# A change to a kernel

A Trainium2 kernel in Tile. Each change is traced through the code before it is run; then its result is given, and at the end why.

## The inputs

From the reference program:

~~~python
D_MODEL = 1024
BATCH = 1
SEQ = 1024
DEPTH = 2
CTX_LEN = 256
GRID_W = 64
ROPE_THETA = 10000.0
EPS = 1e-6
BLOCK = 128
HEAD_DIM = 64
D_MIX = D_MODEL
MLA_HEADS = 4
MLA_NOPE = 64
MLA_ROPE = 32
MLA_V = 64
MLA_Q_RANK = 256
MLA_KV_RANK = 128
GQA_HEADS = 4
GQA_KV_HEADS = 2
SWA_HEADS = 4
SWA_KV_HEADS = 2
WINDOW = 128
SSD_HEADS = 4
SSD_HEAD_DIM = 64
SSD_GROUPS = 2
SSD_STATE = 128
SSD_CONV = 5
SSD_CHUNK = 128
SSD_INNER = SSD_HEADS * SSD_HEAD_DIM
SSD_CONV_DIM = SSD_INNER + 2 * SSD_GROUPS * SSD_STATE
A_WIDTHS = (MLA_Q_RANK, MLA_KV_RANK, MLA_ROPE, MLA_HEADS * MLA_V)
B_WIDTHS = (GQA_HEADS * HEAD_DIM, GQA_KV_HEADS * HEAD_DIM, GQA_KV_HEADS * HEAD_DIM, GQA_HEADS * HEAD_DIM)
C_WIDTHS = (SWA_HEADS * HEAD_DIM, SWA_KV_HEADS * HEAD_DIM, SWA_KV_HEADS * HEAD_DIM, SWA_HEADS * HEAD_DIM)
D_WIDTHS = (SSD_INNER, SSD_CONV_DIM, 2 * SSD_HEADS)
IN_WIDTHS = A_WIDTHS + B_WIDTHS + C_WIDTHS + D_WIDTHS
IN_COLS = sum(IN_WIDTHS)
~~~

The reference program's inputs, by name, type and shape:

~~~text
x: float32 [1, 1024, 1024]
c: float32 [1, 1024]
ctx: float32 [1, 256, 1024]
c_ctx: float32 [1024]
norm_w: float32 [2, 1024]
w_mod: float32 [2, 1024, 3072]
b_mod: float32 [2, 3072]
w_in: float32 [2, 1024, 3240]
mla_q_norm: float32 [2, 256]
mla_kv_norm: float32 [2, 128]
mla_w_q_up: float32 [2, 256, 384]
mla_w_kv_up: float32 [2, 128, 512]
gqa_q_norm: float32 [2, 64]
gqa_k_norm: float32 [2, 64]
swa_sink: float32 [2, 4]
ssd_conv_w: float32 [2, 5, 768]
ssd_conv_b: float32 [2, 768]
ssd_a_log: float32 [2, 2, 4]
ssd_dt_bias: float32 [2, 2, 4]
ssd_d: float32 [2, 4]
ssd_norm_w: float32 [2, 256]
w_out: float32 [2, 1024, 1024]
final_norm_w: float32 [1024]
~~~

## The kernel

This version passes the check below. Parts that the changes do not touch are left out, as marked.

~~~python
from contextlib import ExitStack
import numpy as np
import concourse.bass as bass
import concourse.tile as tile
from concourse import mybir
from concourse._compat import with_exitstack
F32 = mybir.dt.float32
F32R = mybir.dt.float32r
AF = mybir.ActivationFunctionType
ALU = mybir.AluOpType
AX = mybir.AxisListType
PSUM = bass.MemoryType.PSUM
DRAM = bass.MemoryType.DRAM
P = 128
DM = 1024
NCTX = 256
NLAT = 1024
NT = NCTX + NLAT
NTILE = NT // P
NSLOT = 35
LEAD = 2
RD = 2
RD2 = 0
BATCH = 2
N_LATE = 3
AFTER = 3
X_AT = 0
FETCH_AT = ((0, 0), (0, 2))
FIRST = ((0, 0), (0, 1), (0, 2), (1, 0), (1, 1), (1, 2))
POOL_FM = (13, 14, 15, 16, 17, 10)
POOL_TM = ()
UP_RATE = {17: 2, 18: 2, 19: 2}
SCALE_V = True
AHEAD = 1
SIDE0, SIDE1 = 2, 7
MAKE_AT = (1, 0)
THIRD = 3
TA_V = (0,)
EPS = 1e-6
CON_W = 2232
GROUPS = [(0, 256), (256, 512), (768, 512)]
MLA_SCALE = 96.0 ** -0.5
HEAD_SCALE = 0.125
PC_BMOD, PC_NW, PC_QN, PC_KVN, PC_CW, PC_CB, PC_SN, PC_N = 0, 24, 32, 34, 35, 65, 71, 73
PR_DTB, PR_AL, PR_SINK, PR_SKIP, PR_GQ, PR_GK, PR_N = 0, 8, 16, 20, 24, 88, 152
FM_CQ, FM_CKV, FM_KRDT, FM_GATE, FM_Z, FM_X, FM_B, FM_C, FM_N = 0, 2, 3, 4, 10, 12, 14, 16, 18
@with_exitstack
def hybrid_block(ctx, tc, x, ctxt, c_t, w_fm, w_tm, w_mod, b_gate, p_col, p_row, w_qu, w_kvu, w_out,
                 fnw, consts, rope_tm, rope_fm, out, dbg=None):
    nc = tc.nc
    DEPTH = w_fm.shape[0]
    cp = ctx.enter_context(tc.tile_pool(name="cp", bufs=1))
    sp = ctx.enter_context(tc.tile_pool(name="sp", bufs=1))
    tp = ctx.enter_context(tc.tile_pool(name="tp", bufs=1))
    dp = ctx.enter_context(tc.tile_pool(name="dp", bufs=1, space=DRAM))
    pp = ctx.enter_context(tc.tile_pool(name="pp", bufs=1, space=PSUM))
    mm = nc.tensor.matmul
    free_slots = list(range(NSLOT))
    class Slot:
        def __init__(self, shape, dt, name):
            assert free_slots, f"no slot left for {name}"
            self.i = free_slots.pop(0)
            self.t = sp.tile(shape, dt, tag=f"s{self.i}", name=name)
        def free(self):
            free_slots.append(self.i)
    class Tok:
        def __init__(self, cx, lat):
            self.cx, self.lat = cx, lat
        def __call__(self, lo, n, p0=0, p1=P):
            if lo < NCTX:
                return self.cx[p0:p1, lo:lo + n]
            return self.lat[p0:p1, lo - NCTX:lo - NCTX + n]
        def tile(self, t, p0=0, p1=P):
            return self(t * P, P, p0, p1)
    def toks(names, dt, with_ctx=True):
        out_, slots = [], []
        pack = None
        for i, nm in enumerate(names):
            if with_ctx and i % 4 == 0:
                pack = Slot([P, 4, NCTX], dt, nm + "_cx")
                slots.append(pack)
            lat = Slot([P, NLAT], dt, nm)
            slots.append(lat)
            out_.append(Tok(pack.t[:, i % 4, :] if with_ctx else None, lat.t))
        return out_, slots
    def free_all(slots):
        for s in slots:
            s.free()
    def small(shape, name, tag, bufs=2, dt=F32):
        return tp.tile(shape, dt, tag=tag, bufs=bufs, name=name)
    def ring(tag, bufs, cols):
        def f(shape=(P, cols), dt=F32, name=tag):
            return tp.tile(list(shape), dt, tag=tag, bufs=bufs, name=name)
        return f
    tm, ac, bg = ring("tm", 8, 512), ring("ac", 3, 1024), ring("bg", 6, 1024)
    PS_BUFS = {"MX": 3, "S2": 3, "ACC": 2, "TR": 2}
    def ps(tag, name=None):
        return pp.tile([P, 512], F32, tag=tag, bufs=PS_BUFS[tag], name=name or f"ps_{tag}")
    def mm3(o, lh, ll, rh, rl, first, last):
        mm(o, lhsT=lh, rhs=rh, start=first, stop=False)
        mm(o, lhsT=ll, rhs=rh, start=False, stop=False)
        return mm(o, lhsT=lh, rhs=rl, start=False, stop=last)
    def f32(ap):
        return ap.bitcast(F32)
    con = cp.tile([P, CON_W], F32, name="con")
    con_at = [0]
    s80 = cp.tile([P, 7, 80], F32, name="s80")
    def const(shape):
        n = int(np.prod(shape[1:]))
        v = con[:, con_at[0]:con_at[0] + n]
        con_at[0] += n
        assert con_at[0] <= CON_W
        return v if len(shape) == 2 else v.rearrange("p (a b) -> p a b", a=shape[1])
    base = const([P, 4 * P])
    nc.sync.dma_start(out=base, in_=consts[:, 0:4 * P])
    ident, tri_u, tri_l, ones = [base[:, i * P:(i + 1) * P] for i in range(4)]
    rtm, cs = const([P, 8, 96]), const([P, 8, 32])
    mask_f = bg(name="mask_f")
    nc.sync.dma_start(out=mask_f[:, 0:5 * P], in_=consts[:, 4 * P:])
    mask_r = cp.tile([P, 6 * P], F32R, name="mask_r")
    nc.vector.tensor_copy(mask_r[:, 0:5 * P], mask_f[:, 0:5 * P])
    nc.vector.tensor_copy(mask_r[:, 5 * P:6 * P], ident)
    ident_r = mask_r[:, 5 * P:6 * P]
    st_r = [mask_r[:, 3 * P:4 * P], mask_r[:, 4 * P:5 * P]]
    mhalf = const([P, 16])
    nc.vector.memset(mhalf, -0.5)
    nc.vector.memset(cs, 0.0)
    c_raw = const([P, 8, 2])
    nc.sync.dma_start(out=c_raw, in_=c_t)
    c_th = const([P, 8, 2])
    nc.scalar.activation(out=c_th, in_=c_raw, func=AF.Tanh, scale=0.5)
    nc.vector.scalar_tensor_tensor(out=c_th, in0=c_th, scalar=1.0, in1=c_raw, op0=ALU.add, op1=ALU.mult)
    nc.vector.tensor_scalar(out=cs[:, :, 0:2], in0=c_th, scalar1=0.5, scalar2=None, op0=ALU.mult)
    d_q = [dp.tile([P, 2, 2, NT], F32, name=f"d_q{i}") for i in range(2)]
    d_k = [dp.tile([P, 2, NT], F32, name=f"d_k{i}") for i in range(2)]
    d_v = [dp.tile([NT, P], F32, name=f"d_v{i}") for i in range(2)]
    d_c = [dp.tile([P, 2, NT], F32, name=f"d_c{i}") for i in range(3)]
    d_qa = [dp.tile([96, 2, NT], F32, name=f"d_qa{i}") for i in range(4)]
    d_ka = [dp.tile([P, 2, NT], F32, name=f"d_ka{i}") for i in range(2)]
    d_va = [dp.tile([P, NT], F32, name=f"d_va{i}") for i in range(2)]
    d_kr = dp.tile([32, 2, NT], F32, name="d_kr")
    d_gate = [dp.tile([P, NT], F32, name=f"d_gate{i}") for i in range(8)]
    d_xbc = [dp.tile([P, NT], F32, name=f"d_xbc{i}") for i in range(6)]
    d_xbt = [dp.tile([P, NT], F32, name=f"d_xbt{i}") for i in range(4)]
    d_gr = [dp.tile([2, DM], F32, name=f"d_gr{i}") for i in range(DEPTH)]
    d_rs = [dp.tile([8, P], F32, name=f"d_rs{i}") for i in range(4)]
    n_unit = [0]
    d_rms = [dp.tile([NTILE, P], F32, name=f"d_rms{i}") for i in range(3)]
    n_rms = [0]
    d_x = dp.tile([NT, DM], F32, name="d_x")
    pcol, prow, modt = {}, {}, {}
    def load_params(L):
        pcol[L] = const([P, PC_N])
        nc.sync.dma_start(out=pcol[L], in_=p_col[L])
        prow[L] = const([P, PR_N])
        nc.sync.dma_start(out=prow[L], in_=p_row[L])
    def load_tok(t, src, with_ctx=True):
        if with_ctx:
            nc.sync.dma_start(out=t.cx, in_=src[:, 0:NCTX])
        nc.sync.dma_start(out=t.lat, in_=src[:, NCTX:NT])
    def mod_steps(L):
        st = {}
# ... lines 163 to 183 left out
        def take(kind, i):
            w = st.pop((kind, i)) if (kind, i) in st else load((kind, i))
            if i < (3 if kind == "g" else 15) and (L > 0 or kind == "g"):
                st[kind, i + 1] = load((kind, i + 1))
            return w
        def step_a(i):
# ... lines 190 to 193 left out
            for j in range(4):
                mm(st["a"][32 * j:32 * j + 32, 0:256], lhsT=cs[:, 2 * i4 + j // 2, :], rhs=w[j], start=(i4 == 0), stop=(i4 == 3))
            if i4 == 3:
                row = tm(name="mrow")
                nc.scalar.copy(row[:, 0:256], st["a"][:, 0:256])
                pt_ = ps("TR", name="ps_modt")
                for b in range(2):
                    nc.tensor.transpose(pt_[:, b * P:(b + 1) * P], row[:, b * P:(b + 1) * P], ident)
                m = const([P, 8]).rearrange("p (n b s) -> p n b s", n=2, b=2)
                pv = pt_[:, 0:256].rearrange("p (b o n q) -> p o n b q", b=2, o=2, n=2)
                nc.vector.tensor_tensor(
                    out=m, in0=pv[:, 0, :, :, 0:2],
                    in1=pcol[L][:, PC_BMOD:PC_BMOD + 16].rearrange("p (n h b) -> p h n b", n=2, h=4)[:, part, :, :]
                    .unsqueeze(3).to_broadcast([P, 2, 2, 2]), op=ALU.add)
                nc.vector.tensor_tensor(out=m, in0=pv[:, 1, :, :, 0:2], in1=m, op=ALU.add)
                a = const([P, 2, 2])
                nc.vector.scalar_tensor_tensor(
                    out=a, in0=m[:, 1, :, :], scalar=1.0,
                    in1=pcol[L][:, PC_NW + 2 * part:PC_NW + 2 * part + 2].unsqueeze(2).to_broadcast([P, 2, 2]),
                    op0=ALU.add, op1=ALU.mult)
                modt[L, part] = (a, m[:, 0, :, :])
        def step_g(i):
# ... lines 216 to 218 left out
            for j in range(4):
                mm(st["g"][32 * j:32 * j + 32, :], lhsT=cs[:, 2 * i + j // 2, :], rhs=w[j], start=(i == 0), stop=(i == 3))
            if i == 3:
                g = tm(name="grow")
                for j in range(2):
                    r, odd = slice(32 * j, 32 * j + 2), slice(32 * j + 64, 32 * j + 66)
                    nc.sync.dma_start(out=g[r, :], in_=b_gate[L, j:j + 1, :].to_broadcast([2, 512]))
                    nc.vector.tensor_tensor(out=g[r, :], in0=st["g"][r, :], in1=g[r, :], op=ALU.add)
                    nc.vector.tensor_tensor(out=g[r, :], in0=st["g"][odd, :], in1=g[r, :], op=ALU.add)
                    nc.sync.dma_start(out=d_gr[L][:, j * 512:(j + 1) * 512], in_=g[r, :])
        return [lambda i=i: step_a(i) for i in range(16)], [lambda i=i: step_g(i) for i in range(4)]
    def split(dst_hi, dst_lo, src, eng):
        nc.scalar.copy(dst_hi, src)
        eng.tensor_tensor(out=dst_lo, in0=src, in1=f32(dst_hi), op=ALU.subtract)
    def split_w(src, name, n=1024, eng=None):
        raw = bg((P, n), name=name + "_raw")
        nc.sync.dma_start(out=raw, in_=src)
        hi = Slot([P, n], F32R, name + "_hi")
        lo = Slot([P, n], F32R, name + "_lo")
        nc.scalar.copy(hi.t, raw)
        (eng or nc.vector).tensor_tensor(out=lo.t, in0=raw, in1=f32(hi.t), op=ALU.subtract)
        return hi, lo
    def fm_rms(srcs, nfeat, eps, groups, consumer, soon, done=lambda: None):
        t0, t1 = min(lo for lo, n in groups) // P, NTILE
        nt, ns = t1 - t0, len(srcs)
        ssq = small([P, NTILE], "ssqf", "ssqf", 2)
        for t in range(t0, t1, 4 // ns):
            pst = ps("TR", name="ps_ssq")
            for u in range(t, min(t1, t + 4 // ns)):
                c = (u - t) * ns * P
                for i in range(ns):
                    nc.tensor.transpose(pst[:, c + i * P:c + (i + 1) * P], srcs[i].tile(u), ident)
                junk = tm((P, 256), name="sqj")
                nc.scalar.activation(out=junk[:, :ns * P], in_=pst[:, c:c + ns * P], func=AF.Square,
                                     accum_out=ssq[:, u - t0:u - t0 + 1])
        rs = small([P, NTILE], "rs", "rs", 3)
        nc.vector.tensor_scalar(out=rs[:, :nt], in0=ssq[:, :nt], scalar1=1.0 / nfeat, scalar2=eps,
# ... lines 256 to 259 left out
        def second():
            prs = ps("TR", name="ps_rst")
            nc.tensor.transpose(prs[0:nt, 0:P], rs[:, :nt], ident)
            row = tm((NTILE, P), name="rsrow")
            nc.scalar.copy(row[0:nt, :], prs[0:nt, 0:P])
            nc.sync.dma_start(out=dr[t0:t1, :], in_=row[0:nt, :])
            rbs = []
            for (lo, n) in groups:
                rb = tm(name="rsb")
                rbs.append(rb)
                nc.sync.dma_start(out=rb[:, :n], in_=dr[lo // P:(lo + n) // P, :].rearrange("t q -> (t q)").unsqueeze(0)
                                  .to_broadcast([P, n]))
            soon.append([RD2, lambda: third(rbs)])
        def third(rbs):
            for (lo, n), rb in zip(groups, rbs):
                for i in range(len(srcs)):
                    consumer(i, lo, n, rb[:, :n])
            done()
        return second
    def half_ssq(xt, j, ssq):
        junk = tm(name="junk")
        nc.scalar.activation(out=junk, in_=xt[:, j * 512:(j + 1) * 512], func=AF.Square, accum_out=ssq[:, j:j + 1])
    def unit_rms(xt, ssq=None):
        if ssq is None:
            ssq = small([P, 2], "ssq", "ssq", 4)
            for j in range(2):
                half_ssq(xt, j, ssq)
        rs = small([P, 1], "xrs", "xrs", 4)
        nc.vector.tensor_tensor(out=rs, in0=ssq[:, 0:1], in1=ssq[:, 1:2], op=ALU.add)
        nc.vector.tensor_scalar(out=rs, in0=rs, scalar1=1.0 / DM, scalar2=EPS, op0=ALU.mult, op1=ALU.add)
        nc.gpsimd.tensor_tensor(out=rs, in0=rs, in1=mhalf[:, 0:1], op=ALU.pow)
        return rs
    def x_hat(xt, ssq=None):
        rs = unit_rms(xt, ssq)
        nc.vector.tensor_scalar(out=xt, in0=xt, scalar1=rs, scalar2=None, op0=ALU.mult)
    def order(L):
        return GROUPS if L == 0 else GROUPS[1:] + GROUPS[:1]
    def alloc_ht(half):
        hh, s1 = toks([f"hh{4 * half + k}" for k in range(4)], F32R)
        hl, s2 = toks([f"hl{4 * half + k}" for k in range(4)], F32R)
        return hh, hl, s1 + s2
    def transposed(xs, lo, n, k):
        pst = ps(["S2", "ACC", "MX"][k % 3], name="ps_xt")
        for t in range(n // P):
            nc.tensor.transpose(pst[:, t * P:(t + 1) * P], xs[lo // P + t].t[:, k * P:(k + 1) * P], ident)
        return pst[:, :n]
    def early_ht(xs, groups):
        raw = {}
        for lo, n in groups:
            per = 1024 // n
            for k in range(8):
                if k % per == 0:
                    raw[lo, k // per] = Slot([P, per, n], F32, "xt")
                (nc.scalar.copy if k % 2 else nc.vector.tensor_copy)(raw[lo, k // per].t[:, k % per, :], transposed(xs, lo, n, k))
            for t in range(n // P):
                xs.pop(lo // P + t).free()
        return raw
    def make_ht(L, xs, ht, raw, group, part):
        a_mod, sh = modt[L, part]
        hh, hl, _ = ht
        lo, n = group
        s = 1 if lo < NCTX else 0
        early = lo // P not in xs
        per = 1024 // n
        for k in range(2 * part, 2 * part + 2):
# ... lines 325 to 340 left out
    class Ssd:
        def __init__(self, L, need_ctx):
            self.L, self.need_ctx, self.pr = L, need_ctx, prow[L]
        def decays(self, dt_raw):
            pr = self.pr
            pdt = ps("TR", name="ps_dt")
            for t in range(NTILE):
                nc.tensor.transpose(pdt[:, t * 8:t * 8 + 8], dt_raw.tile(t, 0, 8), ident[0:8, 0:8])
# ... lines 349 to 385 left out
        def alloc_y(self):
            (self.y, self.y_slots) = toks(["yd0", "yd1"], F32, self.need_ctx)
        def steps(self, g):
            S = {}
# ... lines 390 to 392 left out
            def begin():
                S["pack"] = Slot([P, 4, NCTX], F32, "ssd_cx")
                S["pack2"] = Slot([P, 4, NCTX], F32, "st_cx")
                for i, nm in enumerate(("xt", "bt")):
                    S[nm + "_s"] = Slot([P, NLAT], F32, nm)
                    S[nm] = Tok(S["pack"].t[:, i, :], S[nm + "_s"].t)
                    load_tok(S[nm], d_xbt[2 * i + g])
                for d in range(2):
                    S["sts", d] = Slot([P, NLAT], F32, "st")
                    S["st", d] = Tok(S["pack2"].t[:, d, :], S["sts", d].t)
                    nc.gpsimd.memset(S["st", d].tile(order[d][0]), 0.0)
            def weigh(i):
                xw = tm((P, 256), name="xw")
                for d in range(2):
                    t, c0 = order[d][i], g * 4 + d * 2
                    nc.gpsimd.tensor_tensor(out=xw[:, d * P:(d + 1) * P].rearrange("p (h e) -> p h e", h=2),
                                            in0=S["xt"].tile(t).rearrange("p (h e) -> p h e", h=2),
                                            in1=dec[:, t, c0:c0 + 2].unsqueeze(2).to_broadcast([P, 2, 64]), op=ALU.mult)
                S["xw", i] = xw
            def state(i):
# ... lines 413 to 417 left out
                for d in range(2):
# ... lines 419 to 421 left out
                    mm(pst[:, 0:P], lhsT=S["bt"].tile(t), rhs=xw[:, d * P:(d + 1) * P], start=True, stop=True)
                    s, sn = S["st", d].tile(t), S["st", d].tile(nx)
# ... lines 424 to 427 left out
            def middle():
                S["bt_s"].free()
                for i, nm in enumerate(("bf", "cf")):
                    S[nm + "_s"] = Slot([P, NLAT], F32, nm)
                    S[nm] = Tok(S["pack"].t[:, 2 + i, :], S[nm + "_s"].t)
                    load_tok(S[nm], d_xbc[2 + 2 * i + g], need_ctx)
            def scaled(o, tri, w, vec):
                if vec:
                    nc.vector.tensor_scalar(out=o, in0=tri, scalar1=w, scalar2=None, op0=ALU.mult)
                else:
                    nc.scalar.activation(out=o, in_=tri, func=AF.Copy, scale=w)
            def chunk_a(t):
# ... lines 440 to 463 left out
                mm(pcb[:, 0:P], lhsT=S["bf"].tile(t), rhs=S["cf"].tile(t), start=True, stop=True)
# ... lines 465 to 468 left out
            def chunk_b(t):
                wm = S.pop(("wm", t))
                py = ps("ACC", name="ps_y")
                xt = S["xt"].tile(t)
# ... lines 473 to 475 left out
                for d in range(2):
                    mm(py[:, d * P:(d + 1) * P], lhsT=S["cf"].tile(t), rhs=S["st", d].tile(t), start=True, stop=True)
# ... lines 478 to 489 left out
            def chunk_c(t):
                yy = S.pop(("yy", t))
                pyt = ps("TR", name="ps_yt")
                nc.tensor.transpose(pyt[:, 0:P], yy, ident)
                nc.scalar.copy(self.y[g].tile(t), pyt[:, 0:P])
            def end():
                free_all([S[k] for k in ("pack", "pack2", "xt_s", "bf_s", "cf_s", ("sts", 0), ("sts", 1))])
            t0 = 0 if need_ctx else 2
            def chunk(t):
                for f, u in ((chunk_a, t), (chunk_b, t - 1), (chunk_c, t - 2)):
                    if t0 <= u < NTILE:
                        f(u)
# ... lines 502 to 512 left out
            def cons(i, lo, n, rb):
                nc.vector.scalar_tensor_tensor(out=self.y[i](lo, n), in0=self.y[i](lo, n),
                                               scalar=pcol[L][:, PC_SN + i:PC_SN + i + 1], in1=rb,
                                               op0=ALU.mult, op1=ALU.mult)
            return fm_rms(self.y, 256, 4 * EPS, groups, cons, soon)
    def fetch(L, j):
        if j[0] == "tm":
            br, half = j[1]
            return [split_w(w_tm[L, br, half, :, u, :], f"wtm{u}", eng=nc.gpsimd if (br * 2 + half, u) in POOL_TM else None)
                    for u in range(2)]
        return [split_w(w_fm[L, j[1]], "wfm", eng=nc.gpsimd if j[1] in POOL_FM else None)]
    def products(ht, w, lo, n, tag="MX", each=lambda: None, ks=range(8), p=None):
        hh, hl, _ = ht
        hi, lo_ = w[0]
        if p is None:
            p = ps(tag, name="ps_fm")[:, :n]
        for k in ks:
            c = slice(k * P, (k + 1) * P)
            r = mm3(p, hi.t[:, c], lo_.t[:, c], hh[k](lo, n), hl[k](lo, n), k == 0, k == 7)
            each()
        return p, r
    def in_proj(L, ht, need_ctx, side, follow, both, begun, make_last):
        hh, hl, ht_slots = ht
        res = {}
        ALLG = order(L)
        LATG = ALLG if need_ctx else GROUPS[1:]
        ssd = Ssd(L, need_ctx)
        (dt_raw,), dt_slots = toks(["dt"], F32)
        def ev_copy(key):
            def f(lo, n, p):
                nc.scalar.copy(res[key](lo, n), p)
            return f
        rf = []
        def load_rope_fm():
            u = Slot([P, NLAT], F32, "rfm")
            nc.sync.dma_start(out=u.t[64:128, :], in_=rope_fm)
            return u
# ... lines 550 to 563 left out
        def ev_gate(i):
            def f(lo, n, p):
                th = tm(name="th")
                nc.scalar.activation(out=th[:, :n], in_=p, func=AF.Tanh, scale=0.5)
                nc.vector.scalar_tensor_tensor(out=th[:, :n], in0=th[:, :n], scalar=1.0, in1=p, op0=ALU.add, op1=ALU.mult)
                nc.sync.dma_start(out=d_gate[i][:, lo:lo + n], in_=th[:, :n])
            return f
        def conv_prep(i, has_ctx):
            xl = Slot([P, NLAT], F32, "xc")
            xc = tm((P, NCTX), name="xcc") if has_ctx else None
            def f(lo, n, p):
                nc.scalar.copy(xc if lo < NCTX else xl.t[:, lo - NCTX:lo - NCTX + n], p)
            return (xl, xc), f
# ... lines 577 to 599 left out
                    def turn(th=th, lo=lo, n=n):
                        pst = ps("S2", name="ps_sxt")
                        for t in range(n // P):
                            nc.tensor.transpose(pst[:, t * P:(t + 1) * P], th[:, t * P:(t + 1) * P], ident)
                        tt = tm(name="xbt")
                        nc.scalar.copy(tt[:, :n], pst[:, :n])
                        nc.sync.dma_start(out=d_xbt[i][:, lo:lo + n], in_=tt[:, :n])
# ... lines 607 to 674 left out
        todo, soon = [], []
        def flush(ins, all_=False):
            with tc.issue_after(ins.ins):
                for f in [f for f in soon if f[0] <= 0 or all_]:
                    soon.remove(f)
                    f[1]()
                while all_ and soon:
                    soon.pop(0)[1]()
            for f in soon:
                f[0] -= 1
        def run(n):
            for _ in range(n):
                if todo:
                    todo.pop(0)()
        def after_decays():
            ssd.decays(dt_raw)
            free_all(dt_slots)
        def start_ssd():
            ssd.alloc_y()
            for g in range(2):
                todo.extend(ssd.steps(g))
        def norm(keys, nfeat, groups, col, c0, done):
            srcs = [res[k] for k in keys]
            def cons(i, lo, n, rb):
                x_ = srcs[i](lo, n)
                nc.vector.scalar_tensor_tensor(out=x_, in0=x_, scalar=pcol[L][:, col + i:col + i + 1],
                                               in1=rb, op0=ALU.mult, op1=ALU.mult)
                hl_ = bg((P, 2, 512), F32R, name="chl")
                split(hl_[:, 0, :n], hl_[:, 1, :n], x_, nc.vector)
                nc.sync.dma_start(out=d_c[c0 + i][:, :, lo:lo + n], in_=f32(hl_[:, :, :n]))
            soon.append([RD, fm_rms(srcs, nfeat, EPS, groups, cons, soon, done)])
        def up_steps():
            W = {}
            def begin():
                rf.append(load_rope_fm())
                W["q"] = split_w(w_qu[L], "wqu")
                raw = bg((P, 512), name="wku_raw")
                nc.sync.dma_start(out=raw, in_=w_kvu[L])
                W["ks"] = Slot([P, 2, 512], F32R, "wku")
                W["k"] = [W["ks"].t[:, e, :] for e in range(2)]
                split(*W["k"], raw, nc.vector)
            def latent(i, lo, n):
                r = bg((P, 2, 512), F32R, name="c")
                nc.sync.dma_start(out=f32(r[:, :, :n]), in_=d_c[i][:, :, lo:lo + n])
                return r[:, 0, :n], r[:, 1, :n]
            def load(lo, n):
                W["ck", lo] = latent(2, lo, n)
            def load_q(lo, n):
                W["cq"] = [latent(k, lo, n) for k in range(2)]
            def keys(pair, lo, n):
                wh, wl = [w[:, pair * P:pair * P + P] for w in W["k"]]
                p = ps("TR", name="ps_k")
                mm3(p[:, :n], wh, wl, *W["ck", lo], True, True)
                r = bg((P, 2, 512), F32R, name="ka")
                split(r[:, 0, :n], r[:, 1, :n], p[:, :n], nc.vector)
                nc.sync.dma_start(out=d_ka[pair][:, :, lo:lo + n], in_=f32(r[:, :, :n]))
            def values(lo, t0):
                wh, wl = [w[:, 256:512] for w in W["k"]]
                nh, nl = W["ck", lo]
                p = ps("TR", name="ps_v")
                for u in range(2):
                    t = t0 + u
                    c = slice(t * P - lo, (t + 1) * P - lo)
                    mm3(p[:, u * 256:u * 256 + 256], nh[:, c], nl[:, c], wh, wl, True, True)
                r = tm((P, 2, 256), name="va")
                nc.scalar.copy(r.rearrange("p i (t c) -> p t i c", t=2), p.rearrange("p (t i c) -> p t i c", t=2, i=2))
                for pair in range(2):
                    nc.sync.dma_start(out=d_va[pair][:, t0 * P:(t0 + 2) * P], in_=r[:, pair, :])
# ... lines 743 to 761 left out
            def end():
                free_all(W["q"])
                W["ks"].free()
                rf.pop().free()
# ... lines 766 to 782 left out
        def before_cq():
            run(1000)
            soon.append([RD, ssd.finish(soon)])
            res["ssd"] = ssd
            (res["cq", 0], res["cq", 1], res["ckv"]), res["slots"] = toks(["cq0", "cq1", "ckv"], F32)
        def free_c():
            free_all(res["slots"])
        jobs.append(("fm", FM_CQ, LATG, ev_copy(("cq", 0)), before_cq, None))
        jobs.append(("fm", FM_CQ + 1, LATG, ev_copy(("cq", 1)), None,
                     lambda: norm([("cq", 0), ("cq", 1)], 256, LATG, PC_QN, 0, lambda: None)))
        jobs.append(("fm", FM_CKV, ALLG, ev_copy("ckv"), None,
                     lambda: norm(["ckv"], 128, GROUPS, PC_KVN, 2, free_c)))
        for br in range(2):
            for half in range(2):
# ... lines 797 to 799 left out
        jobs.append(("fm", FM_GATE + 5, LATG, ev_gate(5), None, None))
        xp, ev = conv_prep(jobs[1][3], True)
        evs = [jobs[0][3], ev]
        rf.append(load_rope_fm())
        for i, g in ((0, 0), (0, 1), (1, 0), (1, 1), (0, 2), (1, 2)) if L else FIRST:
            if (i, g) == FETCH_AT[min(L, 1)]:
                nxt = fetch(L, jobs[2])
            if (i, g) == MAKE_AT:
# ... lines 808 to 811 left out
            if (i, g) == (0, 2):
                after_decays()
                rf.pop().free()
        conv_fin(jobs[1][3], xp, True)
        for u in both[0] + both[1]:
            free_all(u)
        for ji, j in enumerate(jobs):
            if ji < 2:
                continue
            w, nxt = nxt, None
            if j[4] is not None:
                j[4]()
            if ji + 1 < len(jobs):
                nxt = fetch(L, jobs[ji + 1])
            pieces, units = [], 0
            if ji >= len(jobs) - 2:
                if ji == len(jobs) - 2:
                    flush(ins, True)
                    for f in up:
                        f()
# ... lines 832 to 838 left out
                def each():
                    nonlocal units
                    for _ in range(-(-len(pieces) // units) if units else 0):
                        pieces.pop(0)()
                    units -= 1
# ... lines 844 to 860 left out
            else:
# ... lines 862 to 864 left out
                for ti, t in enumerate(j[2][::2]):
                    p = ps("MX", name="ps_tm")
                    for u in range(2):
                        for k in range(8):
                            ins = mm3(p[:, u * 256:u * 256 + 256], hh[k].tile(t + u), hl[k].tile(t + u),
# ... lines 870 to 885 left out
            for u in w:
                free_all(u)
            if j[5] is not None:
                j[5]()
        free_all(ht_slots)
        return res
    def attention(L, res, need_ctx, y, late):
# ... lines 893 to 895 left out
        def ones_row(tok, row):
            for lo, n in ((0, NCTX), (NCTX, NLAT)):
                nc.vector.tensor_copy(tok(lo, n, row, row + 1), ones[row:row + 1, 0:1].to_broadcast([1, n]))
        def rows(tok, p0, src, with_ctx=True):
            p1 = p0 + src.shape[0]
            if with_ctx:
                nc.sync.dma_start(out=f32(tok.cx[p0:p1, :]), in_=src[:, 0:NCTX])
            nc.sync.dma_start(out=f32(tok.lat[p0:p1, :]), in_=src[:, NCTX:NT])
        def prep_a(op, pair):
            def begin():
                ks, s0 = toks(["kh0", "kl0", "kh1", "kl1"], F32R)
                qs, s1 = toks(["qh0", "ql0", "qh1", "ql1"], F32R, need_ctx)
                op["free"] += s0 + s1
                op["k"] = [(ks[0], ks[1]), (ks[2], ks[3])]
                op["q"] = [(qs[0], qs[1]), (qs[2], qs[3])]
                for e in range(2):
                    for h in range(2):
                        rows(qs[2 * h + e], 0, d_qa[2 * pair + h][:, e, :], need_ctx)
                        rows(ks[2 * h + e], 0, d_ka[pair][h * 64:h * 64 + 64, e, :])
                        rows(ks[2 * h + e], 64, d_kr[:, e, :])
                for h in range(2):
                    ones_row(ks[2 * h], 96)
            def values():
                (op["v"], op["gate"]), slots = toks(["va", "gate"], F32)
                op["free"] += slots
                load_tok(op["v"], d_va[pair])
                load_tok(op["gate"], d_gate[pair], need_ctx)
            op.update(kd=96, scale=MLA_SCALE, br=0, pair=pair, free=[])
            return [begin, values]
        def prep_g(op, br, pair):
            def begin():
                ks, s0 = toks(["kk", "k1"], F32R)
                pack = s0[0].t
                if need_ctx:
                    qs, s1 = toks(["qq0", "qq1", "ql0", "ql1"], F32R, False)
                    pk2 = Slot([P, 4, NCTX], F32R, "pk2")
                    state["pk2"] = [pk2]
                    for i, q in enumerate(qs):
                        q.cx = (pack if i < 2 else pk2.t)[:, (2 + i) % 4, :]
                    state["cx"] = [f32(pk2.t[:, 2 + i, :]) for i in range(2)]
                else:
                    qs, s1 = toks(["qq0", "qq1", "ql0", "ql1"], F32R, False)
                    state["pk2"] = s0[:1]
                    s0 = s0[1:]
                    state["cx"] = [f32(pack[:, 2 + i, :]) for i in range(2)]
                op["free"] += s0 + s1
                op["k"] = [tuple(ks)]
                op["q"] = [(qs[0], qs[2]), (qs[1], qs[3])]
                hk, hq = slice(pair * 64, pair * 64 + 64), [slice(h * 64, h * 64 + 64) for h in range(2)]
                rows(ks[0], 0, d_k[br - 1][hk, 0, :])
                for e in range(2):
                    for h in range(2):
                        rows(qs[h], e * 64, d_q[br - 1][hq[h], 0, pair, :], need_ctx)
                rows(ks[0], 64, d_k[br - 1][hk, 1, :])
                rows(ks[1], 0, d_k[br - 1][hk, 0, :])
                for h in range(2):
                    rows(qs[2 + h], 0, d_q[br - 1][hq[h], 1, pair, :], need_ctx)
                ones_row(ks[1], 64)
            def values():
                cx = state["cx"]
                gate, = slots = toks(["gate"], F32, False)[1]
                op["gate"] = Tok(cx[1], gate.t)
                if pair == 0:
                    vt, = state["late"] = toks(["vt"], F32, False)[1]
                    state["vt"] = Tok(cx[0], vt.t)
                    state["late"] = state["late"] + state["pk2"]
                    dv = d_v[br - 1].rearrange("(t p) c -> p t c", p=P)
                    for dst, src in ((cx[0], dv[:, 0:2, :]), (vt.t, dv[:, 2:, :])):
                        nc.sync.dma_start(out=dst.rearrange("p (t c) -> p t c", c=P), in_=src)
                    op["free"] += slots
                else:
                    op["free"] += slots + state["late"] + state["pk2"]
                op["v"] = state["vt"]
                load_tok(op["gate"], d_gate[br * 2 + pair], need_ctx)
            op.update(kd=64, scale=HEAD_SCALE, br=br, pair=pair, free=[])
            return [begin, values]
        def maxima(op, gi):
            lo, n = GROUPS[gi]
            nt = n // P
            br, kd = op["br"], op["kd"]
            km = kd if br == 0 else P
            npc = 1 if gi == 0 else (3 if br < 2 else 2)
            st = {}
            def scored(h, parts, dst):
                qh = op["q"][h][0]
                kh = op["k"][h][0] if br == 0 else op["k"][0][0]
                p = ps("MX", name="ps_s")
                w = parts[0][2]
                for u, (t, k0, w, mo) in enumerate(parts):
                    o = p[:, u * w:(u + 1) * w]
                    mm(o, lhsT=qh(lo + t * P, P, 0, km), rhs=kh(k0, w, 0, km), start=True, stop=mo is None)
                    if mo is not None:
                        mm(o, lhsT=ident_r, rhs=mask_r[:, mo:mo + w], start=False, stop=True)
                nu = len(parts)
                nc.vector.tensor_reduce(out=dst, in_=p[:, :nu * w].rearrange("p (u k) -> p u k", u=nu), axis=AX.X, op=ALU.max)
            def begin():
                st["mp"] = small([P, 2, 4, 3], "mp", "mp", 2)
            def ctx_part(h, t2):
                scored(h, [(t2 + u, 0, NCTX, None) for u in range(2)], st["mp"][:, h, t2:t2 + 2, 0])
            def lat_part(h, t, c):
                if br < 2:
                    scored(h, [(t, NCTX + c * 512, 512, None)], st["mp"][:, h, t, 1 + c:2 + c])
                else:
                    i = lo // P + t
                    j0, j1 = max(2, i - 1), min(NTILE - 1, i + 1)
                    scored(h, [(t, j0 * P, (j1 - j0 + 1) * P, (j0 - i + 1) * P)], st["mp"][:, h, t, 1:2])
            def end():
                mt = small([P, 8], "mt", "mt", 2)
                mv = mt[:, 0:2 * nt].rearrange("p (h t) -> p h t", h=2)
                nc.vector.tensor_reduce(out=mv, in_=st["mp"][:, :, 0:nt, 0:npc], axis=AX.X, op=ALU.max)
                if br == 2:
                    p0 = op["pair"] * 2
                    nc.vector.tensor_tensor(out=mv, in0=mv, in1=sink8[:, p0:p0 + 2].unsqueeze(2).to_broadcast([P, 2, nt]), op=ALU.max)
                pm = ps("TR", name="ps_m")
                nc.tensor.transpose(pm[0:2 * nt, 0:P], mt[:, :2 * nt], ident)
                ng = tm((8, P), F32R, name="ng")
                nc.scalar.activation(out=ng[0:2 * nt, :], in_=pm[0:2 * nt, 0:P], func=AF.Copy, scale=-1.0)
                for h in range(2):
                    nc.sync.dma_start(out=f32(op["q"][h][1](lo, n, kd, kd + 1)), in_=f32(ng[h * nt:(h + 1) * nt, :]))
            r = [begin]
            for h in range(2):
                r += [lambda h=h, t=t: ctx_part(h, t) for t in range(0, nt, 2)]
                if gi > 0:
                    r += [lambda h=h, t=t, c=c: lat_part(h, t, c) for t in range(nt) for c in range(2 if br < 2 else 1)]
            return r + [end]
        def key_blocks(br, gi):
            lo, n = GROUPS[gi]
            if gi == 0:
                return [(kb, 0, n, None) for kb in range(2)]
            if br < 2:
                return [(kb, 0, n, None) for kb in range(NTILE)]
            r = [(kb, 0, n, None) for kb in range(2)]
            i0, i1 = lo // P, (lo + n) // P - 1
            for j in range(max(2, i0 - 1), min(NTILE - 1, i1 + 1) + 1):
                a, b = max(i0, j - 1), min(i1, j + 1)
                r.append((j, (a - i0) * P, (b - a + 1) * P, (a - j + 1) * P))
            return r
        def main(op, gi, pieces, tail):
            lo, n = GROUPS[gi]
            nt = n // P
            br, kd = op["br"], op["kd"]
            acc = ps("ACC", name="ps_acc")
            sums = [None]
            blocks = key_blocks(br, gi)
            def scores(bi):
                kb, c0, w, mo = blocks[bi]
                k = lambda tok, rows: tok.tile(kb, 0, rows)
                pts = bg((P, 2, 512), name="P")
                for h in range(2):
                    st = ps("S2", name="ps_st")[:, :w]
                    q0, q1 = op["q"][h]
                    q = lambda tok, rows: tok(lo + c0, w, 0, rows)
                    if br == 0:
                        k0, k1 = op["k"][h]
                        mm(st, lhsT=k(k0, 96), rhs=q(q0, 96), start=True, stop=False)
                        mm(st, lhsT=k(k1, 96), rhs=q(q0, 96), start=False, stop=False)
                        mm(st, lhsT=k(k0, 97), rhs=q(q1, 97), start=False, stop=True)
                    else:
                        k0, k1 = op["k"][0]
                        mm(st, lhsT=k(k0, 128), rhs=q(q0, 128), start=True, stop=False)
                        if mo is not None:
                            mm(st, lhsT=ident_r, rhs=mask_r[:, mo:mo + w], start=False, stop=False)
                        mm(st, lhsT=k(k1, 65), rhs=q(q1, 65), start=False, stop=True)
                    nc.scalar.activation(out=pts[:, h, :w], in_=st, func=AF.Exp, scale=op["scale"])
                return pts
            def values(bi, pts):
                kb, c0, w, mo = blocks[bi]
                for h in range(2):
                    v0 = h * 64 if br == 0 else op["pair"] * 64
                    mm(acc[h * 64:h * 64 + 64, c0:c0 + w], lhsT=op["v"].tile(kb)[:, v0:v0 + 64], rhs=pts[:, h, :w],
                       start=(bi == 0), stop=(bi == len(blocks) - 1))
            def add(bi, pts):
                kb, c0, w, mo = blocks[bi]
                if bi == 0:
                    sums[0] = pts
                elif bi == 1:
                    s = ac((P, 2, 512), name="ac")
                    nc.gpsimd.tensor_tensor(out=s[:, :, :n], in0=sums[0][:, :, :n], in1=pts[:, :, :n], op=ALU.add)
                    sums[0] = s
                else:
                    s = sums[0]
                    for h in range(2):
                        eng = nc.vector if h == 0 and bi % 2 == 0 else nc.gpsimd
                        eng.tensor_tensor(out=s[:, h, c0:c0 + w], in0=s[:, h, c0:c0 + w], in1=pts[:, h, :w], op=ALU.add)
            todo = []
            def flush_values():
                for bi, pts in todo:
                    values(bi, pts)
                todo.clear()
            total, done = len(pieces), 0
            batch = []
            for bi in range(len(blocks)):
                pts = scores(bi)
                batch.append((bi, pts))
                add(bi, pts)
                if len(batch) == BATCH or bi == len(blocks) - 1:
                    for _ in range(2 if len(tail) > 3 else 1):
# ... lines 1093 to 1096 left out
                    batch = []
                want = min(total, -(-total * (bi + 1) // max(1, len(blocks) - LEAD)))
                while done < want:
                    pieces[done]()
                    done += 1
            if br == 2:
                for h in range(2):
                    hd = op["pair"] * 2 + h
                    es = tm(name="es")
                    nc.scalar.activation(out=es[64:65, :n], in_=f32(op["q"][h][1](lo, n, 64, 65)), func=AF.Exp,
                                         scale=HEAD_SCALE, bias=pr[64:65, PR_SINK + hd:PR_SINK + hd + 1])
                    nc.vector.tensor_tensor(out=sums[0][64:65, h, :n], in0=sums[0][64:65, h, :n], in1=es[64:65, :n], op=ALU.add)
            o = tm(name="o")
            last_unit = gi == gorder[-1]
            def output():
                flush_values()
                nc.scalar.copy(o[:, :n], acc[:, :n])
                nc.gpsimd.tensor_tensor(out=o[:, :n], in0=o[:, :n], in1=op["gate"](lo, n), op=ALU.mult)
                if last_unit:
                    free_all(op["free"])
            ss = small([P, 8], "asum", "asum", 2)
            def token_sums(h):
                pss = ps("TR", name="ps_sum")
                for t in range(nt):
                    nc.tensor.transpose(pss[:, t * P:(t + 1) * P], sums[0][:, h, t * P:(t + 1) * P], ident)
                for t in range(nt):
                    junk = tm((P, P), name="junk")
                    nc.scalar.activation(out=junk, in_=pss[:, t * P:(t + 1) * P], func=AF.Copy, scale=2.0,
                                         accum_out=ss[:, h * nt + t:h * nt + t + 1])
                if h == 1:
                    nc.vector.reciprocal(out=ss[:, :2 * nt], in_=ss[:, :2 * nt])
            def finish():
                pr_ = ps("TR", name="ps_rt")
                nc.tensor.transpose(pr_[0:2 * nt, 0:P], ss[:, :2 * nt], ident)
                row = tm((8, P), name="rrow")
                nc.scalar.copy(row[0:2 * nt, :], pr_[0:2 * nt, 0:P])
# ... lines 1133 to 1136 left out
                for h in range(2):
                    nc.sync.dma_start(out=rb[h * 64:h * 64 + 64, :n],
                                      in_=dr[h * nt:(h + 1) * nt, :].rearrange("t q -> (t q)").unsqueeze(0).to_broadcast([64, n]))
                nc.vector.tensor_tensor(out=y[br * 2 + op["pair"]](lo, n), in0=rb[:, :n], in1=o[:, :n], op=ALU.mult)
            return tail + [output, lambda: [token_sums(h) for h in range(2)], finish]
        sink8 = const([P, 4])
        nc.vector.tensor_scalar(out=sink8, in0=pr[:, PR_SINK:PR_SINK + 4], scalar1=8.0, scalar2=None, op0=ALU.mult)
# ... lines 1144 to 1146 left out
        def prep(br, pair):
            op = ops[br, pair] = {}
            r = prep_a(op, pair) if br == 0 else prep_g(op, br, pair)
            return r + maxima(op, 1)
# ... lines 1151 to 1175 left out
    def out_proj(L, y, need_ctx, wo, tail, y_slots):
# ... lines 1177 to 1180 left out
        for s in ([0, 1] if need_ctx else [0]):
            gb[s] = ac(name="gb")
            nc.sync.dma_start(out=gb[s], in_=d_gr[L][s:s + 1, :].to_broadcast([P, DM]))
        if last:
            fw = Slot([P, DM], F32, "fw")
            nc.sync.dma_start(out=fw.t, in_=fnw.to_broadcast([P, DM]))
        xs = {}
        def prep(t):
            c = slice(t * P, (t + 1) * P)
            yh, yl = bg((P, 8, P), F32R, name="yh"), bg((P, 8, P), F32R, name="yl")
            for k in range(8):
                nc.scalar.copy(yh[:, k, :], y[k].tile(t))
                nc.vector.tensor_tensor(out=yl[:, k, :], in0=y[k].tile(t), in1=f32(yh[:, k, :]), op=ALU.subtract)
            if t == NTILE - 1:
                free_all([u for u in y_slots if not need_ctx or u.t.shape[1] == NLAT])
            xt = Slot([P, DM], F32, "xres")
            if L == 0:
# ... lines 1198 to 1204 left out
        for t in ts:
            c = slice(t * P, (t + 1) * P)
            yh, yl, xt = nxt
            g = gb[1 if t < 2 else 0]
            if t != ts[-1]:
                nxt = prep(ts[ts.index(t) + 1])
            for j in range(2):
                p = ps("S2", name="ps_o")
                js = slice(j * 512, (j + 1) * 512)
                for k in range(8):
                    mm3(p, yh[:, k, :], yl[:, k, :], wo[k][0].t[:, js], wo[k][1].t[:, js], k == 0, k == 7)
# ... lines 1216 to 1221 left out
            if t == ts[0]:
                for f in tail:
                    f()
            if not last:
                if t >= 2:
                    nc.sync.dma_start(out=d_x[c, :], in_=xt.t)
                x_hat(xt.t, ssq)
                xs[t] = xt
            else:
                rs = unit_rms(xt.t, ssq)
                for j in range(2):
                    js = slice(j * 512, (j + 1) * 512)
                    nc.vector.scalar_tensor_tensor(out=xt.t[:, js], in0=xt.t[:, js], scalar=rs, in1=fw.t[:, js],
                                                   op0=ALU.mult, op1=ALU.mult)
# ... lines 1236 to 1245 left out
    def load_x(ts):
        for t in ts:
            xs[t] = Slot([P, DM], F32, "x0")
            nc.sync.dma_start(out=xs[t].t, in_=ctxt[t * P:(t + 1) * P, :] if t < 2 else x[t * P - NCTX:(t + 1) * P - NCTX, :])
    def add_half(ht):
        for a, b in zip(ht, alloc_ht(len(ht[0]) // 4)):
            a += b
# ... lines 1253 to 1261 left out
    def unit(i, g, part):
        begun[i, g] = products(ht, both[i], *GROUPS[g], tag="S2" if i else "MX", ks=range(2 * part, 2 * part + 2),
                               p=begun.get((i, g)))[0]
    def made(g, part):
        make_ht(0, xs, ht, raw, g, part)
        if part < 3:
            due.extend(lambda i=i: unit(i, GROUPS.index(g), part) for i in range(2))
# ... lines 1269 to 1302 left out
        def make_last():
            for part in range(4 if L else 0):
                make_ht(L, xs, ht, {}, order(L)[2], part)
# ... lines 1306 to 1315 left out
            def first():
                if len(wo) < 8 and len(free_slots) >= 2:
                    raw = bg(name="wo_raw")
                    nc.sync.dma_start(out=raw, in_=w_out[L, len(wo)])
                    st.extend([raw, Slot([P, 1024], F32R, "wo_hi"), Slot([P, 1024], F32R, "wo_lo")])
                    wo.append(st[1:])
            def half(j):
                if st:
                    js = slice(j * 512, (j + 1) * 512)
                    nc.vector.tensor_copy(st[1].t[:, js], st[0][:, js])
                    nc.vector.tensor_tensor(out=st[2].t[:, js], in0=st[0][:, js], in1=f32(st[1].t[:, js]), op=ALU.subtract)
            return [first, lambda: None, lambda: half(0), lambda: half(1)]
        def follow(res):
            for i in range(2):
                y[6 + i] = res["ssd"].y[i]
            gen.append(attention(L, res, need_ctx, y, late))
            return next(gen[0])
# ... lines 1333 to 1335 left out
_INS = ["x", "ctxt", "c_t", "w_fm", "w_tm", "w_mod", "b_gate", "p_col", "p_row", "w_qu", "w_kvu", "w_out",
        "fnw", "consts", "rope_tm", "rope_fm"]
_OUTS = [((NLAT, DM), "float32")]
def _rope_tables(rot_dim):
    f = np.float32
    rows = NLAT // 64
    row = np.repeat(np.arange(rows, dtype=f), 64)
    col = np.tile(np.arange(64, dtype=f), rows)
    nf = rot_dim // 4
    inv = f(10000.0) ** (-np.arange(nf, dtype=f) / f(nf))
    ang = np.concatenate([row[:, None] * inv, col[:, None] * inv], axis=-1).astype(f)
    return np.cos(ang), np.sin(ang)
def layout(x, c, ctx, c_ctx, norm_w, w_mod, b_mod, w_in, mla_q_norm, mla_kv_norm, mla_w_q_up, mla_w_kv_up,
           gqa_q_norm, gqa_k_norm, swa_sink, ssd_conv_w, ssd_conv_b, ssd_a_log, ssd_dt_bias, ssd_d, ssd_norm_w,
           w_out, final_norm_w):
    A = lambda a: np.asarray(a)
    f = np.float32
    L = norm_w.shape[0]
# ... lines 1354 to 1393 left out
def kernel(**inputs):
# ... lines 1395 to 1400 left out
    for name in _INS:
        a = data[name]
        arrays[f"in_{name}_dram"] = a
        args.append(nc.dram_tensor(f"in_{name}_dram", a.shape, mybir.dt.from_np(a.dtype), kind="ExternalInput").ap())
    for i, (shape, dtype) in enumerate(_OUTS):
        dt = mybir.dt.from_np(np.dtype(dtype))
        args.append(nc.dram_tensor(f"out_{i}_dram", shape, dt, kind="ExternalOutput").ap())
# ... lines 1408 to 1412 left out
~~~

## The check

Each version is built for the chip and then run in the instruction-level simulator with its race detector on. The run must end, and the outputs must be finite and agree with the reference within bounds. A version can fail by a data race, a semaphore race, a deadlock, NaN or inf, wrong values, a read of memory that it has not written, or a refusal by the build. The simulator fills memory that was never written with NaN and refuses most reads of bytes that still belong to an earlier tile. Tile gives a tile its slot at its first write; tiles of one tag take their slots in the order in which the code first writes them, while other ready work may be reordered; a deadlock over slots is found when the kernel is built.

## Change 1, to the kernel above

~~~diff
--- before.py
+++ after.py
@@ -117,11 +117,10 @@
     rtm, cs = const([P, 8, 96]), const([P, 8, 32])
     mask_f = bg(name="mask_f")
     nc.sync.dma_start(out=mask_f[:, 0:5 * P], in_=consts[:, 4 * P:])
-    mask_r = cp.tile([P, 6 * P], F32R, name="mask_r")
-    nc.vector.tensor_copy(mask_r[:, 0:5 * P], mask_f[:, 0:5 * P])
-    nc.vector.tensor_copy(mask_r[:, 5 * P:6 * P], ident)
-    ident_r = mask_r[:, 5 * P:6 * P]
+    mask_r = cp.tile([P, 5 * P], F32R, name="mask_r")
+    nc.vector.tensor_copy(mask_r, mask_f[:, 0:5 * P])
     st_r = [mask_r[:, 3 * P:4 * P], mask_r[:, 4 * P:5 * P]]
+    win = mask_r.bitcast(F32)
     mhalf = const([P, 16])
     nc.vector.memset(mhalf, -0.5)
     nc.vector.memset(cs, 0.0)
@@ -983,9 +982,12 @@
                 w = parts[0][2]
                 for u, (t, k0, w, mo) in enumerate(parts):
                     o = p[:, u * w:(u + 1) * w]
-                    mm(o, lhsT=qh(lo + t * P, P, 0, km), rhs=kh(k0, w, 0, km), start=True, stop=mo is None)
+                    mm(o, lhsT=qh(lo + t * P, P, 0, km), rhs=kh(k0, w, 0, km), start=True, stop=True)
                     if mo is not None:
-                        mm(o, lhsT=ident_r, rhs=mask_r[:, mo:mo + w], start=False, stop=True)
+                        junk = tm(name="mjunk")
+                        nc.vector.tensor_tensor_reduce(out=junk[:, :w], in0=o, in1=win[:, mo:mo + w], scale=1.0, scalar=-3e38,
+                                                       op0=ALU.add, op1=ALU.max, accum_out=dst)
+                        return
                 nu = len(parts)
                 nc.vector.tensor_reduce(out=dst, in_=p[:, :nu * w].rearrange("p (u k) -> p u k", u=nu), axis=AX.X, op=ALU.max)
             def begin():
@@ -1053,9 +1055,14 @@
                     else:
                         k0, k1 = op["k"][0]
                         mm(st, lhsT=k(k0, 128), rhs=q(q0, 128), start=True, stop=False)
-                        if mo is not None:
-                            mm(st, lhsT=ident_r, rhs=mask_r[:, mo:mo + w], start=False, stop=False)
                         mm(st, lhsT=k(k1, 65), rhs=q(q1, 65), start=False, stop=True)
+                    if mo is not None:
+                        b0, b1 = mo // P, (mo + w) // P - 1
+                        blocks_of = lambda v, b: v.rearrange("p (b c) -> p b c", c=P)[:, b, :]
+                        outer = slice(0 if b0 == 0 else 2 - b0, (2 if b1 == 2 else 0) - b0 + 1, 2)
+                        v = blocks_of(st, outer)
+                        nc.vector.tensor_tensor(out=v, in0=v, in1=blocks_of(win[:, 0:3 * P], slice(outer.start + b0, outer.stop + b0, 2)),
+                                                op=ALU.add)
                     nc.scalar.activation(out=pts[:, h, :w], in_=st, func=AF.Exp, scale=op["scale"])
                 return pts
             def values(bi, pts):
~~~

### Trace

1. The diff, hunk by hunk.
   - Setup: `mask_r` in pool `cp` shrinks from 6·P to 5·P columns of F32R. `ident_r` goes, and `win = mask_r.bitcast(F32)` appears.
   - `scored` in `maxima`: the score matmul into tag "MX" always closes with `stop=True`. The mask matmul is replaced by `tensor_tensor_reduce` on the vector engine, which writes a new tile "mjunk" of tag "tm" (8 slots of 512 columns) and puts the maximum into `dst`, then returns.
   - `scores` in `main`: the mask matmul into the "S2" bank goes. After the closing matmul a vector `tensor_tensor` adds mask blocks 0 and 2 in place, before the Exp.

2. Names and first writes. The copy `nc.vector.tensor_copy(mask_r, mask_f[:, 0:5 * P])` writes all 640 columns, so `win` and `st_r` (columns 384 to 639) have a writer before any use. A whole tile as operand already appears in `nc.scalar.copy(hi.t, raw)`, and a bitcast whole tile in `f32(hi.t)`. Slicing a bitcast view happens where `state["cx"]` holds `f32(pk2.t[:, 2 + i, :])` and a `Tok` indexes it. Both printed readers of `ident_r` are removed by the diff. The left-out lines cannot be checked for another. The pool shrinks by 512 bytes per partition, so space is no question.

3. Is the early `return` in `scored` safe? It would drop parts if a masked call carried several. Masked parts come only from the `else` of `lat_part`, whose list has one entry, so u = 0 and `o = p[:, 0:w]`. For gi = 1: lo = 256, t = 0, i = 2, j0 = 2, j1 = 3, so w = 256 and mo = 128. For t = 1, i = 3, j0..j1 = 2..4, w = 384, mo = 0. For gi = 2, t = 3, i = 9, j0..j1 = 8..9, w = 256, mo = 0. mo + w is at most 384, inside both the three window blocks and the 512-column junk tile. `dst` is `mp[:, h, t, 1:2]`, one value per partition, as an accumulator output needs. `end` reads `0:npc` with npc = 2: column 0 from `ctx_part`, column 1 from here. Nothing is left unwritten.

4. Does the fused instruction compute the same maximum? op0 adds `o` and the mask, scale 1.0 changes nothing, and op1 max starts from -3e38, below any finite score in practice. One maximum over w columns replaces the old reduce with u = 1. Its inputs are one PSUM tensor and one SBUF tensor. The Trainium skill's PSUM page forbids two PSUM tensor inputs on VectorE, which is not the case here. Output and accumulator are fp32 in SBUF. The exact argument form of `tensor_tensor_reduce` has no other use in the printed code, so its acceptance is a residual uncertainty.

5. Can "mjunk" lock the tm ring? The tile is written by one instruction and read by none, so it needs one slot for one instruction. A lock would need eight tm tiles live across a piece of `maxima`. Across a piece, `o` of an earlier unit is held from `output` to `finish`. `row` and `rb` are born and consumed inside `finish`, and `es` and "ng" are short-lived as well. A strict rotation would be worse: `o` followed by eight masked junks would return to `o`'s slot. But `token_sums` already writes 2·4 = 8 tm junks for a 512-token unit between `output` and `finish`, with `o` live; under rotation the eighth would need that slot. Slots therefore come from those that are free. First writes follow code order, so no later tile takes the slot ahead. With one or a few long holders the ring has room.

6. The block arithmetic in `scores`. For gi = 1, i0 = 2 and i1 = 5:
   - j = 2: a..b = 2..3, w = 256, mo = 128, b0 = 1, b1 = 2. `outer` = slice(1, 2, 2): score block 1, mask slice(2, 3, 2), block 2.
   - j = 3 and j = 4: w = 384, mo = 0, b0 = 0, b1 = 2. slice(0, 3, 2): blocks 0 and 2 on both sides.
   - j = 5: a..b = 4..5, w = 256, mo = 0, b1 = 1. slice(0, 1, 2): block 0 with mask block 0.
   - j = 6: w = 128, mo = 0, b1 = 0. slice(0, 1, 2), block 0.

   For gi = 2, i0 = 6 and i1 = 9: j = 5 has a = b = 6, w = 128, mo = 256, b0 = b1 = 2. The start is 0 and stop 1 for scores, and slice(2, 3, 2) for the mask: block 2. j = 6 repeats the j = 2 case, j = 7 and 8 the full case, and j = 9 the j = 5 case of the first group. No stop passes its dimension, and the two shapes always match: [128, 1, 128] or [128, 2, 128].

7. May the middle block be skipped? Mask block 1 pairs a query block with its own key block. The largest distance there is 127, below `WINDOW = 128`, so a window mask is zero there. The constants come from `layout`, partly left out, but this matches the mask's use at `mo=(j0 - i + 1) * P`, where block 1 is always j = i. Blocks 0 and 2 work with rows as queries or as keys, as the old matmul used the same columns in both places.

8. Arithmetic order in `scores`. Before, mask came ahead of the `k1` matmul, whose row 64 adds minus the maximum; now it comes after. The sum is equal up to rounding, and a masked entry still goes to a large negative value that Exp sends to zero. `win` reads the same F32R-written values as fp32. The Exp still has `scale=op["scale"]` after the add.

9. Is the in-place PSUM add legal and ordered? It writes fp32, satisfying the PSUM page's 4-byte rule, and reads one PSUM input. PE writes, vector modifies, scalar reads, all on one "S2" tile. Could two engines touch that bank together? Tile orders dependent accesses, and the view `v` derives from `st`, so the chain matmul, add, activation is tracked. The removed matmul was a middle member of its group; `start=True` remains on the first and `stop=True` on the last. In `maxima` the single matmul carries both. The vector write happens after the group closes, so no later accumulation depends on written-bits there.

10. Neighbours on the vector engine: both inputs of each new instruction start at partition 0, so no mixed-quadrant SBUF pair arises, and only one is in SBUF. `tensor_reduce` of `end` reads `mp` after the accumulator output; the dependence is on a tile operand, as with `accum_out=ssq` elsewhere.

11. Weighing. No fault follows from the printed lines. The riskiest new access is the stepped in-place add on `st`, closed by `outer` giving matching blocks in every j of both groups. Next is the new tm tile, closed by its single-instruction life. What remains is the builder's acceptance of `tensor_tensor_reduce` and stepped slices, and left-out readers of `ident_r`. The forecast is a pass.

Verdict before the run: it passes the check (chance of passing: 82 in 100).

### Result

The version passed the check. It also gave the right result on a Trainium2 chip.

## Why change 1 passed

A near version produced NaN or inf:

~~~text
NonfiniteError: dt.float32@ps_st_8658_set:[[512, 128], [1, 384]]_acted has 1 nonfinite elements, 0.002034505208333333%
~~~

From that version to this one:

~~~diff
--- before.py
+++ after.py
@@ -1057,11 +1057,12 @@
                         mm(st, lhsT=k(k0, 128), rhs=q(q0, 128), start=True, stop=False)
                         mm(st, lhsT=k(k1, 65), rhs=q(q1, 65), start=False, stop=True)
+                    if mo is not None:
+                        b0, b1 = mo // P, (mo + w) // P - 1
+                        blocks_of = lambda v, b: v.rearrange("p (b c) -> p b c", c=P)[:, b, :]
+                        outer = slice(0 if b0 == 0 else 2 - b0, (2 if b1 == 2 else 0) - b0 + 1, 2)
+                        v = blocks_of(st, outer)
+                        nc.vector.tensor_tensor(out=v, in0=v, in1=blocks_of(win[:, 0:3 * P], slice(outer.start + b0, outer.stop + b0, 2)),
+                                                op=ALU.add)
                     nc.scalar.activation(out=pts[:, h, :w], in_=st, func=AF.Exp, scale=op["scale"])
-                if mo is not None:
-                    for e, c in ((0, 0), (1, w - P)):
-                        if (mo == 0, mo + w == 3 * P)[e]:
-                            v = pts[:, :, c:c + P]
-                            nc.vector.scalar_tensor_tensor(out=v, in0=v, scalar=3e38, op0=ALU.min, op1=ALU.mult,
-                                                           in1=(tri_u, tri_l)[e].unsqueeze(1).to_broadcast([P, 2, P]))
                 return pts
             def values(bi, pts):
~~~

The pass could most easily have broken where the mask meets Exp. `maxima` takes the maximum with the window mask included, so a key outside the window can score above the subtracted maximum by any amount.

This version runs `nc.vector.tensor_tensor(out=v, in0=v, ... op=ALU.add)` on `st` before `nc.scalar.activation(... func=AF.Exp, scale=op["scale"])`. The masked entry is then driven down before Exp. `outer` selects blocks 0 and 2; block 1 pairs a tile with itself, at distance 127 at most, so it needs no mask.

The near version ran Exp on the raw difference and afterwards applied `scalar=3e38, op0=ALU.min, op1=ALU.mult` with a triangle. With scale 0.125, a difference above about 710 overflows fp32. The message names the activation result of `ps_st` with 384 columns: 1 of 128 · 384 = 49152 elements, 0.0020345 %. Likely that element was a masked key; its position is not printed.

The later minimum would have turned +inf into 3e38 and the triangle into 0, but the check, as the message shows, refuses a non-finite value on the way. The near version on a chip: not run.

The trace in hindsight. The forecast was right. Step 8 decided it by noting that the mask still precedes Exp and that a masked entry "still goes to a large negative value that Exp sends to zero". It did not name the overflow that threatens when a maximum over the window meets an unmasked score. Step 6's block pairs recount correctly for both groups. 

The result settles two doubts of step 11: the builder accepts `tensor_tensor_reduce` and the stepped slices, and no left-out line still needs `ident_r`. Steps 7 and 8 rested on mask values made in the partly left-out `layout`.

To carry over. When a mask moves in an attention kernel whose maximum covers only the allowed keys, check that the mask still reaches the score before Exp; clamping and zeroing afterwards leaves an inf on the way that this check refuses.
